# A change to a kernel

A Trainium2 kernel in Tile. Each change is traced through the code before it is run; then its result is given, and at the end why.

## The inputs

From the reference program:

~~~python
D_MODEL = 1024
BATCH = 1
SEQ = 256
DEPTH = 1
DEC_BATCH = 8
DEC_SEQ = 1
PAST_LEN = 1024
PAGE_SIZE = 128
MIX_WIDTH = D_MODEL
H_RET = 8
D_RET = MIX_WIDTH // (2 * H_RET)
H_ATT = 8
D_HEAD = MIX_WIDTH // (2 * H_ATT)
RET_W = H_RET * D_RET
ATT_W = H_ATT * D_HEAD
H_IDX = 8
D_IDX = 64
TOPK_MAX = 256
N_EXPERTS = 32
TOP_K = 4
D_FF = D_MODEL
SWIGLU_LIMIT = 7.0
SWIGLU_ALPHA = 1.702
ROPE_THETA = 10000.0
EPS = 1e-6
CHUNK = 128
Q_BLOCK = 128
IN_COLS = 4 * RET_W + 3 * ATT_W + H_IDX * D_IDX + D_IDX + H_IDX
kernel_name = 'hymba_retention_dsa_moe_adaln_step'
F32 = jnp.float32
_drawn_inputs = setup_inputs
def setup_inputs(seed: int = 0) -> dict:
    key = jax.random.key(seed)
    ks = jax.random.split(key, 32)
    n_pages = PAST_LEN // PAGE_SIZE
    n_used = DEC_BATCH * n_pages
    n_pool = n_used + n_used // 4
    def nrm(k, shape, scale):
        return jax.random.normal(k, shape, F32) * scale
    page_table = jax.random.permutation(ks[0], n_pool)[:n_used].reshape(DEC_BATCH, n_pages).astype(jnp.int32)
    return {
        'x_prompt': nrm(ks[1], (BATCH, SEQ, D_MODEL), 1.0),
        'x_sample': nrm(ks[2], (DEC_BATCH, DEC_SEQ, D_MODEL), 1.0),
        'cache_k': nrm(ks[3], (DEPTH, n_pool, PAGE_SIZE, H_ATT, D_HEAD), 1.0),
        'cache_v': nrm(ks[4], (DEPTH, n_pool, PAGE_SIZE, H_ATT, D_HEAD), 1.0),
        'cache_idx_k': nrm(ks[5], (DEPTH, n_pool, PAGE_SIZE, D_IDX), 1.0),
        'state_ret': nrm(ks[6], (DEPTH, DEC_BATCH, H_RET, D_RET, D_RET), 1.0),
        'page_table': page_table,
        'c_prompt': nrm(ks[7], (BATCH, D_MODEL), 1.0),
        'c_sample': nrm(ks[8], (DEC_BATCH, D_MODEL), 1.0),
        'ada_w': nrm(ks[9], (DEPTH, D_MODEL, 6 * D_MODEL), 0.5 * D_MODEL ** -0.5),
        'ada_b': nrm(ks[10], (DEPTH, 6 * D_MODEL), 0.02),
        'norm1_w': 1.0 + nrm(ks[11], (DEPTH, D_MODEL), 0.02),
        'w_in': nrm(ks[12], (DEPTH, D_MODEL, IN_COLS), D_MODEL ** -0.5),
        'q_norm_w': 1.0 + nrm(ks[13], (DEPTH, D_HEAD), 0.02),
        'k_norm_w': 1.0 + nrm(ks[14], (DEPTH, D_HEAD), 0.02),
        'idx_k_norm_w': 1.0 + nrm(ks[15], (DEPTH, D_IDX), 0.02),
        'ret_gn_w': 1.0 + nrm(ks[16], (DEPTH, RET_W), 0.02),
        'w_out': nrm(ks[17], (DEPTH, MIX_WIDTH, D_MODEL), MIX_WIDTH ** -0.5),
        'norm2_w': 1.0 + nrm(ks[18], (DEPTH, D_MODEL), 0.02),
        'router_w': nrm(ks[19], (DEPTH, D_MODEL, N_EXPERTS), D_MODEL ** -0.5),
        'router_b': nrm(ks[20], (DEPTH, N_EXPERTS), 0.01),
        'w_gate_up': nrm(ks[21], (DEPTH, N_EXPERTS, D_MODEL, 2 * D_FF), D_MODEL ** -0.5),
        'b_gate_up': nrm(ks[22], (DEPTH, N_EXPERTS, 2 * D_FF), 0.01),
        'w_down': nrm(ks[23], (DEPTH, N_EXPERTS, D_FF, D_MODEL), D_FF ** -0.5),
        'b_down': nrm(ks[24], (DEPTH, N_EXPERTS, D_MODEL), 0.01),
    }
def setup_inputs(seed=0):
    import zlib
    import numpy as np
    out = dict(_drawn_inputs(seed))
    spreads = {}
    factors = {'cache_k': 3.323,
     'cache_idx_k': 2.851,
     'q_norm_w': 8.0,
     'k_norm_w': 8.236,
     'idx_k_norm_w': 2.908,
     'ret_gn_w': 7.647,
     'router_b': 9.304,
     'b_gate_up': 28.694,
     'b_down': 35.625,
     'norm2_w': 3.842}
    for name, (base, spread) in spreads.items():
        noise = np.random.default_rng([zlib.crc32(name.encode()), seed]).standard_normal(out[name].shape)
        drawn = base * np.exp(spread * noise) if base else spread * noise
        out[name] = __import__('jax').numpy.asarray(drawn.astype(out[name].dtype))
    for name, factor in factors.items():
        out[name] = (out[name] * factor).astype(out[name].dtype)
    return out
~~~

## The kernel

This version passes the check below. Parts that the changes do not touch are left out, as marked.

~~~python
import math
from contextlib import ExitStack
import numpy as np
import concourse.bass as bass
import concourse.tile as tile
from concourse import mybir
from concourse._compat import with_exitstack
from concourse.masks import make_identity
F32 = mybir.dt.float32
BF16 = mybir.dt.bfloat16
I32 = mybir.dt.int32
AF = mybir.ActivationFunctionType
# ... lines 13 to 15 left out
D = 1024
# ... lines 17 to 19 left out
NE, CAP = 32, 64
# ... lines 21 to 23 left out
RING, RING2 = 4, 10
SPILL_AT = 15
def _consts():
# ... lines 27 to 37 left out
    cp, sp = rot(np.arange(256))
# ... lines 39 to 80 left out
    def pack(d):
        off, o, parts = {}, 0, []
        for k, v in d.items():
            v = np.asarray(v, f).reshape(128, -1)
            off[k] = (o, v.shape[1])
            o += v.shape[1]
# ... lines 87 to 89 left out
@with_exitstack
def hybrid_step(ctx, tc, A, O, KP, KT, DEC, poff, toff, dbg=None, stop=None):
# ... lines 92 to 109 stand in the diff
        wq[0] += 1
        return v
    ident = per.tile([128, 128], F32, name="ident")
    make_identity(nc, ident)
    epsc = per.tile([128, 1], F32, name="epsc")
    V.memset(epsc, EPS)
    ones_b = per.tile([128, 128], BF16, name="ones_b")
    V.memset(ones_b, 1.0)
    kp = per.tile([128, KP.shape[1]], F32, name="kp")
    def P(n, rows=128):
# ... lines 120 to 142 stand in the diff
        return ps.tile([128, 512], F32, name="tr", bufs=2)
    def smp():
        return ps.tile([128, 512], F32, name="sm", bufs=1)
    def thp():
        return ps.tile([128, 512], F32, name="th", bufs=2)
    def t2():
        return b2.tile([128, 512], F32, name="t2")
    def t1():
        return b1.tile([128, 128], F32, name="t1")
    def t8():
        return b8.tile([128, 2048], F32, name="t8")
    def s1():
        return s1p.tile([128, 128], F32, name="s1")
    def s4t():
        return s4.tile([128, D], F32, name="s4")
    def heads(ap, n):
        return ap.rearrange("p (h d) -> p h d", h=n)
    def transpose(out, in_):
        k = in_.shape[0]
        T.transpose(out, in_, ident[:k, :k])
    cr = b4.tile([32, D], F32, name="t4")
    V.memset(cr, 0.0)
    nc.sync.dma_start(cr[0:1, :], A["c_prompt"])
    nc.sync.dma_start(cr[1:9, :], A["c_sample"])
# ... lines 167 to 173 stand in the diff
    V.tensor_copy(cT, pt[:, :256].rearrange("p (a b) -> p a b", a=8))
    def ada_rows(w, cols):
        t = t2()
        G.memset(t, 0.0)
# ... lines 178 to 180 left out
    def ada_part(b, k0, k1, between=None):
# ... lines 182 to 184 left out
        for k in range(k0, k1):
            w = wtile(A["ada_w"][0, 128 * k:128 * k + 128, 2048 * b:2048 * b + 2048], [128, 2048])
            for j in range(4):
                T.matmul(pa[32 * j:32 * j + 32, :], cT[:, k, :], w[:, 512 * j:512 * j + 512],
                         start=(k == k0), stop=(k == k1 - 1))
            if between is not None:
                between(k)
        V.tensor_add(ada[:, b], pa, bias if k0 == 0 else ada[:, b])
# ... lines 193 to 204 stand in the diff
        V.scalar_tensor_tensor(ada[sl, b], ada[sl, b], 1.0, nw[sl], op0=ALU.add, op1=ALU.mult)
    kt_ = prep.tile([128, KT.shape[1]], F32, name="kt")
    def C(n, rows=128):
# ... lines 208 to 215 stand in the diff
            V.memset(x[0:32, 2, :], 0.0)
            nc.sync.dma_start(x[0:8, 2, :], A["x_sample"].rearrange("b t d -> (b t) d"))
            nc.sync.dma_start(x[:, 0:2, :], A["x_prompt"][0].rearrange("(c p) d -> p c d", p=128))
        if k == 3:
            for g in range(4):
                nc.sync.dma_start(pt32[:, g:g + 1], bass.AP(tensor=ptab.tensor, offset=ptab.offset + 16 * g, ap=[[1, 16], [0, 8], [1, 1]]))
# ... lines 222 to 236 left out
    for q in range(4):
        transpose(pt[:, 128 * q:128 * q + 128], ada[:, 0, 128 * q:128 * q + 128])
    V.tensor_copy(AB, pt.rearrange("p (a b) -> p a b", a=4))
    def rms(src, rows, n, scr):
        ss = prep.tile([128, 2], F32, name="rs", bufs=4)
        S.activation(scr, src, AF.Square, accum_out=ss[:rows, 0:1])
        S.activation(ss[:rows, 1:2], ss[:rows, 0:1], AF.Sqrt, bias=epsc[:rows], scale=1.0 / n)
# ... lines 244 to 250 stand in the diff
        xn = b4.tile([128, D], F32, name="t4")
        r = rms(x[:rows, c], rows, D, xn[:rows])
        V.tensor_scalar(xn[:rows], x[:rows, c], r[:rows], None, op0=ALU.mult)
        xns.append(xn)
    for kk in range(4):
# ... lines 256 to 260 left out
        for u in range(2):
            k = 2 * kk + u
            j, q = divmod(k, 4)
            S.activation(hT[:, k, 0:256], pt[:, 256 * u:256 * u + 256], AF.Identity,
                         bias=AB[:, q, 32 * j:32 * j + 1], scale=AB[:, q, 64 + 32 * j:65 + 32 * j])
    G.memset(hT[:, :, 256:288], 0.0)
    pt = trp()
# ... lines 268 to 288 stand in the diff
    def cached_index_keys(g2):
        o = s8.tile([128, 2048], F32, name="s8").rearrange("p (g q m) -> p g q m", g=2, q=8)
        for gg in range(2):
            t = s4t()
            g = 2 * g2 + gg
            G.indirect_dma_start(out=t, out_offset=None, in_=ikv,
# ... lines 295 to 300 left out
        return o
    ik_first = cached_index_keys(0)
# ... lines 303 to 319 stand in the diff
    def rope(out, z, which, c, n, scr):
        rows = z.shape[0]
# ... lines 322 to 331 left out
        rows = z.shape[0]
# ... lines 333 to 362 left out
        return prep.tile([128, 4, 256], F32, name="qkT", bufs=3)
    def rowst():
        return prep.tile([128, 2, 512], F32, name="rows", bufs=3)
# ... lines 366 to 371 left out
    for c in range(3):
        o = pk[:, 128 * c:128 * c + 72] if c < 2 else smk[0:32, :72]
# ... lines 374 to 383 stand in the diff
        rope(o[:, 0:1], z[:, None, :], "idx_k_norm_w", c, 1, t1)
        return o
    for c in range(2):
        z = t1()
        S.activation(z[:, :72], pk[:, 128 * c:128 * c + 72], AF.Copy)
        V.tensor_scalar(iw[:, c], z[:, 64:72], wsc, None, op0=ALU.mult)
# ... lines 390 to 400 left out
    V.tensor_copy(iks[:, :64], o[:, 0])
    iqT = qkt("iqT")
    for c in range(2):
        z, o = t2(), t2()
        S.activation(z, pq[c], AF.Copy)
        rope(heads(o, 8), heads(z, 8), "one", c, 8, t2)
# ... lines 407 to 416 stand in the diff
        V.tensor_copy(heads(sw, 2)[:, 1], iq_s[:, 0])
        pt = thp()
        transpose(pt[:, 0:128], iq_s.rearrange("p e d -> p (e d)"))
        transpose(pt[:, 128:256], sw)
        for e in range(2):
            for f in range(2):
                src = pt[64 * e:64 * e + 64, 128 * f:128 * f + 128].rearrange("p (j t) -> p t j", j=4)[:, 0:8]
                V.tensor_copy(iqx[64 * e:64 * e + 64, :, (e + f) % 2:8:2], src)
        wx = s1()[:32]
        V.memset(wx, 0.0)
        for j in range(4):
# ... lines 428 to 434 stand in the diff
        for g2 in range(2):
            kt = cached_index_keys(g2) if g2 else ik_first
            rl = s4t()
# ... lines 438 to 444 left out
            for c in range(8):
                T.matmul(pcv[:, c, 4 * g2:4 * g2 + 4], rl[:, 128 * c:128 * c + 128], wsel[:, 4 * g2:4 * g2 + 4],
                         start=True, stop=True)
        pt = thp()
        T.matmul(pt[:, :72], C("repT", 32), iks, start=True, stop=True)
        rep = s1()
# ... lines 451 to 457 stand in the diff
        V.tensor_reduce(s2[:, 1], wj[:, 0:8].rearrange("p (j e) -> p e j", e=2), axis=AX.X, op=ALU.add)
        V.scalar_tensor_tensor(s2[:, 0], s2[:, 0], 0.0, s2[:, 1], op0=ALU.max, op1=ALU.mult)
# ... lines 460 to 506 stand in the diff
        cef = ce.rearrange("p c b -> p (c b)")
        pt = thp()
        T.matmul(pt[:, :144], tri_b, cef, start=True, stop=False)
        for d in range(1, 9):
# ... lines 511 to 535 stand in the diff
        V.tensor_scalar(fm[:, 0], fm[:, 0], -BIG, None, op0=ALU.mult)
        pr_ = thp()
        for b in range(8):
            oh = s4.tile([128, 8, 256], BF16, name="s4")
            for c in range(8):
                V.tensor_scalar(oh[:, c], iota_b, pos[:, c, b:b + 1], None, op0=ALU.is_equal)
            for h in range(2):
# ... lines 543 to 551 stand in the diff
    G.memset(mixT[:, :, 256:288], 0.0)
    def normed(col, w, outp, outs):
        pc, sm = zblock(col)
        tt = qkt(w)
        for c in range(2):
            z, o = t2(), t2()
            S.activation(z, pc[c], AF.Copy)
            head_norm(heads(z, 8), 8, t2)
            rope(heads(o, 8), heads(z, 8), w, c, 8, t2)
            if outp is not None:
                G.dma_start(O[outp][0, 0, 128 * c:128 * c + 128].rearrange("t h d -> t (h d)"), o)
            to_T(tt[:, :, 128 * c:128 * c + 128], o)
# ... lines 564 to 570 stand in the diff
        return tt, o
    def sample_rows(n, o):
        dst = O[n].rearrange("l b t h d -> (l b t) (h d)")
        for j in range(4):
            G.dma_start(dst[:, 128 * j:128 * j + 128], o[32 * j:32 * j + 8, :])
# ... lines 576 to 580 left out
        t = t8() if c else b4.tile([128, D], F32, name="t4")
# ... lines 582 to 592 left out
    for c in range(2):
        nk = 128 * (c + 1)
        rl = big(c)
        def put(hs, pv):
# ... lines 597 to 608 stand in the diff
        V.tensor_add(sc, sc, cau[:, 256 - nk:])
        ams.append(sc)
# ... lines 611 to 615 left out
    av = rowst()
# ... lines 617 to 623 stand in the diff
    rk_pc, rk_sm = zblock(512)
    rkT = qkt("rkT")
    kd = rowst()
    for c in range(2):
        z, o = t2(), t2()
        S.activation(z, rk_pc[c], AF.Copy)
        rope(heads(o, 8), heads(z, 8), "eighth", c, 8, t2)
        to_T(rkT[:, :, 128 * c:128 * c + 128], o)
        G.tensor_mul(heads(kd[:, c], 8), heads(o, 8), C("kdec")[:, :, None].to_broadcast([128, 8, 64]))
    z = t1()
    S.activation(z, rk_sm[:, :128], AF.Copy)
# ... lines 635 to 641 stand in the diff
    ck = A["cache_k"].rearrange("l n p h d -> (l n p) (h d)")
    cv = A["cache_v"].rearrange("l n p h d -> (l n p) (h d)")
    def gather(src, b, h):
        t = kgp.tile([128, 512], F32, name="kg")
# ... lines 646 to 659 stand in the diff
                V.tensor_copy(qx[64 * e:64 * e + 64, j, :, 2 * j + e], qkn[64 * e:64 * e + 64, 0, 32 * j + 4 * g2:32 * j + 4 * g2 + 4])
        pS = thp()
        for h in range(2):
            kts = []
            for b in range(4):
                kg = gather(ck, 4 * g2 + b, h)
# ... lines 666 to 671 left out
            for j in range(4):
                for b in range(4):
                    T.matmul(pS[32 * b:32 * b + 32, 128 * h:128 * h + 128], qx[:, j, b, :],
                             kts[b][:, 128 * j:128 * j + 128], start=(j == 0), stop=(j == 3))
        for j in range(4):
            for b in range(4):
# ... lines 678 to 688 stand in the diff
        V.reciprocal(st[:, 2:3], st[:, 1:2])
        V.tensor_scalar(s, s, st[:, 2:3], None, op0=ALU.mult)
        pn = s1()
        V.tensor_scalar(pn, C("pnm")[:, 128 * g2:128 * g2 + 128], s[:, 256:257], None, op0=ALU.mult)
# ... lines 693 to 696 left out
        pT = s2p.tile([128, 512], F32, name="s2")
# ... lines 698 to 705 left out
        om = s2p.tile([128, 512], F32, name="s2")
# ... lines 707 to 719 left out
    def prompt_scores(c):
        nk = 128 * (c + 1)
        s = big(c)
        def put(hs, pv):
            n = pv.shape[1]
# ... lines 725 to 731 stand in the diff
            S.activation(s[:, h, :nk], s[:, h, :nk], AF.Exp, bias=st[:, 0, h:h + 1], scale=0.125, accum_out=st[:, 1, h:h + 1])
        V.reciprocal(st[:, 2], st[:, 1])
        for h in (0, 4):
            V.tensor_mul(s[:, h:h + 4, :nk], s[:, h:h + 4, :nk], st[:, 2, h:h + 4, None].to_broadcast([128, 4, nk]))
# ... lines 736 to 738 left out
        pT = [b4.tile([128, D], F32, name="t4").rearrange("p (h t) -> p h t", h=8) for _ in range(c + 1)]
# ... lines 740 to 783 left out
    S.dma_start(gnw, bass.AP(tensor=a.tensor, offset=a.offset, ap=[[0, 128], [1, 512]]))
# ... lines 785 to 790 left out
        rows = o.shape[0]
# ... lines 792 to 813 left out
    dec = b4.tile([128, D], F32, name="t4").rearrange("p (h i) -> p h i", h=8)
    S.dma_start(dec, DEC.rearrange("p (h i) -> p h i", h=8))
    for c in range(2):
        inn = b4.tile([128, D], F32, name="t4").rearrange("p (h i) -> p h i", h=8)
# ... lines 818 to 827 left out
        else:
# ... lines 829 to 835 left out
            for e in range(2):
                V.tensor_mul(o4[:, e], pb[e][:, :256].rearrange("p (j v) -> p j v", j=4), qd[:, e, :, None].to_broadcast([128, 4, 64]))
            V.tensor_add(o, o, po)
        group_norm(heads(o, 8), heads(rg[:, c], 8), 8, t2)
# ... lines 840 to 846 stand in the diff
    transpose(pt[:, 0:128], rq_s)
# ... lines 848 to 851 left out
    G.memset(qb, 0.0)
# ... lines 853 to 857 left out
    om = s2p.tile([128, 512], F32, name="s2")
# ... lines 859 to 869 left out
    V.tensor_reduce(qs, heads(qk, 2), axis=AX.X, op=ALU.add)
    o = s1()
    kv = s1()
    V.tensor_mul(heads(o, 2), heads(pm[:, :128], 2), C("g1r")[:, :, None].to_broadcast([128, 2, 64]))
    V.tensor_mul(heads(kv, 2), heads(rv_s, 2), qs[:, :, None].to_broadcast([128, 2, 64]))
    V.tensor_add(o, o, kv)
    V.tensor_mul(rg_s, rg_s, gnw_s)
    group_norm(heads(o, 2), heads(rg_s, 2), 2, s1)
# ... lines 878 to 884 stand in the diff
                 C("selt")[:, :, None].to_broadcast([128, 8, 64]))
    for j in range(4):
        S.activation(st_[:, j], st_[:, j], AF.Copy, scale=C("g1s")[:, j:j + 1])
        pv = thp()
        for e in range(2):
            T.matmul(pv[64 * e:64 * e + 64, :], C("ones")[32 * j:32 * j + 32, 0:64], vx[32 * j:32 * j + 32, 512 * e:512 * e + 512],
# ... lines 891 to 895 left out
    if stop == "mixp":
        nc.sync.dma_start(dbg["mixT"], mixT)
        pre.close()
        psx.close()
        return
# ... lines 901 to 906 stand in the diff
    comb = lat.tile([128, 3, NE], F32, name="comb")
    rankm = lat.tile([128, 2, NE], F32, name="rankm")
    cnt = lat.tile([128, NE], F32, name="cnt")
# ... lines 910 to 932 stand in the diff
        if c < 2:
            for n in range(2):
                pc = acc()
                for k in range(8):
                    T.matmul(pc, mixT[:, k, 128 * c:128 * c + 128], wot[k // 2][:, k % 2, 512 * n:512 * n + 512], start=(k == 0), stop=(k == 7))
                t = b4.tile([128, D], F32, name="t4")[:, :512]
                sl = slice(512 * n, 512 * n + 512)
                V.tensor_mul(t, pc, g1b[:, sl])
                V.tensor_add(x[:, c, sl], x[:, c, sl], t)
            return
        sm = smp()
        for k in range(8):
            for j in range(4):
                T.matmul(sm[32 * j:32 * j + 32, :256], mixT[:, k, 256:288], wot[k // 2][:, k % 2, 256 * j:256 * j + 256], start=(k == 0), stop=(k == 7))
        o4 = b4.tile([128, D], F32, name="t4")
        V.tensor_copy(o4[:, :256], sm[:, :256])
# ... lines 949 to 955 stand in the diff
        dst = h2[:, c] if c < 2 else b4.tile([128, D], F32, name="t4")[:8]
# ... lines 957 to 963 stand in the diff
            for k0 in (0, 4):
# ... lines 965 to 967 left out
                S.activation(h2T[:, k0:k0 + 4, 128 * c:128 * c + 128], pt.rearrange("p (k t) -> p k t", k=4), AF.Copy)
# ... lines 969 to 973 left out
    def router(c):
        rows = 128 if c < 2 else 8
# ... lines 976 to 980 left out
        m8 = prep.tile([128, 8], F32, name="m8", bufs=2)
# ... lines 982 to 1016 left out
    V.tensor_copy(cnt, pr[:, 96:128])
    V.tensor_reduce(cmax, cnt, axis=AX.X, op=ALU.max)
# ... lines 1019 to 1040 stand in the diff
        px = pm_.tile([128, 512], F32, name="px").rearrange("p (k t) -> p k t", k=8)
        for k in range(8):
            for c in range(2):
                T.matmul(px[:, k, 8:64], h2[:, c, 128 * k:128 * k + 128], oh[:, c], start=(c == 0), stop=(c == 1))
# ... lines 1045 to 1065 left out
        V.tensor_scalar(hb[0], hb[0], 7.0, None, op0=ALU.min)
        S.activation(sg, hb[0], AF.Sigmoid, scale=1.702)
        V.tensor_scalar(hb[1], hb[1], 7.0, -7.0, op0=ALU.min, op1=ALU.max)
        V.scalar_tensor_tensor(hb[1], hb[1], 1.0, hb[0], op0=ALU.add, op1=ALU.mult)
        V.tensor_mul(sg, sg, hb[1])
        at = sg.rearrange("p (q j t) -> p q j t", q=4, j=2)
        py = pm_.tile([128, 512], F32, name="py")
# ... lines 1073 to 1079 stand in the diff
            transpose(pt[:, 128 * c:128 * c + 128], og[:, c])
        gT = mp.tile([128, 256], F32, name="gT")
        V.tensor_copy(gT, pt[:, :256])
        if first:
            V.tensor_scalar(accs, ys, gsc, None, op0=ALU.mult)
        elif gsc is not None:
            V.scalar_tensor_tensor(accs, ys, gsc, accs, op0=ALU.mult, op1=ALU.add)
        for c in range(2):
# ... lines 1088 to 1090 left out
            for n in range(2):
                sl = slice(512 * n, 512 * n + 512)
# ... lines 1093 to 1097 left out
    def spill():
        n = CAP - 8
        with tc.If(nc.values_load(cmi[0:1, 0:1], min_val=0, max_val=256) > n):
# ... lines 1101 to 1105 left out
            with tc.For_i(0, -(-256 // n) - 1, 1):
# ... lines 1107 to 1110 left out
                with tc.For_i(0, NE, 1) as ev:
                    left = nc.values_load(ci[0:1, bass.ds(ev, 1)], min_val=0, max_val=256)
                    with tc.If(left > 0):
# ... lines 1114 to 1118 left out
                        gt_ = [wtile(wgu[bass.ds(ev, 1), 128 * k:128 * k + 128, :], [128, 2048]) for k in range(8)]
                        dn_ = [wtile(wdn[bass.ds(ev, 1), 256 * k:256 * k + 256, :].rearrange("o (k p) n -> p (o k) n", p=128), [128, 2, D])
                               for k in range(4)]
# ... lines 1122 to 1129 stand in the diff
            transpose(pt[:32, 128 * c:128 * c + 128], comb[:, c])
        T.matmul(pt[:32, 256:384], comb[:32, 2], P("s64", 32), start=True, stop=True)
        V.tensor_copy(cT2, pt[:32, :384].rearrange("p (c t) -> p c t", c=3))
        for c in range(2):
            for n in range(2):
                sl = slice(512 * n, 512 * n + 512)
                pz = pm_.tile([128, 512], F32, name=f"pz{n}")
                T.matmul(pz, cT2[:, c], bd[:, sl], start=True, stop=True)
                V.tensor_add(accp[:, c, sl], accp[:, c, sl], pz)
        py = pm_.tile([128, 512], F32, name="py")
# ... lines 1140 to 1151 stand in the diff
        expert(lambda k: gt_[k], lambda k: dn_[k // 2][:, k % 2], e,
               lambda b: biasT[:, 8 * b:8 * b + 8, e],
               lambda c: rankm[:, c, e:e + 1], lambda c: comb[:, c, e:e + 1], gs[:, e:e + 1], first=(e == 0))
        if e == 1:
# ... lines 1156 to 1165 stand in the diff
    V.tensor_mul(accs, accs, g2s)
    V.tensor_add(xs2, xs2, accs)
    ys_out = O["y_sample"].rearrange("b t d -> (b t) d")
    for n in range(2):
        nc.sync.dma_start(ys_out[:, 512 * n:512 * n + 512], xs2[64 * n:64 * n + 8])
# ... lines 1171 to 1174 left out
def build(nc, inputs, debug=(), stop=None):
    arrays, A, O = {}, {}, {}
    for n, a in inputs.items():
        a = np.ascontiguousarray(a)
        arrays[f"in_{n}"] = a
        A[n] = nc.dram_tensor(f"in_{n}", a.shape, mybir.dt.from_np(a.dtype), kind="ExternalInput").ap()
# ... lines 1181 to 1185 left out
    for s, n in _OUTS:
        O[n] = nc.dram_tensor(f"out_{n}", s, F32, kind="ExternalOutput").ap()
    dbg = {n: nc.dram_tensor(f"dbg_{n}", s, F32, kind="ExternalOutput").ap() for n, s in debug}
    with tile.TileContext(nc) as tc:
        hybrid_step(tc, A, O, KP, KT, DEC, poff, toff, dbg=dbg, stop=stop)
# ... lines 1191 to 1198 left out
~~~

## The check

Each version is built for the chip and then run in the instruction-level simulator with its race detector on. The run must end, and the outputs must be finite and agree with the reference within bounds. A version can fail by a data race, a semaphore race, a deadlock, NaN or inf, wrong values, a read of memory that it has not written, or a refusal by the build. The simulator fills memory that was never written with NaN and refuses most reads of bytes that still belong to an earlier tile. Tile gives a tile its slot at its first write; tiles of one tag take their slots in the order in which the code first writes them, while other ready work may be reordered; a deadlock over slots is found when the kernel is built.

## Change 1, to the kernel above

~~~diff
--- before.py
+++ after.py
@@ -92,18 +92,20 @@
     nc = tc.nc
     dbg = dbg or {}
     V, S, G, T = nc.vector, nc.scalar, nc.gpsimd, nc.tensor
-    def pool(name, bufs=1, space=None):
+    def pool(name, bufs=1, space=None, side=None):
         kw = {} if space is None else {"space": space}
+        if side is not None:
+            kw["side"] = side
         return tc.tile_pool(name=name, bufs=bufs, reuse_waits="tile", **kw)
     ringp = ctx.enter_context(pool("ring", RING))
     per = ctx.enter_context(pool("per"))
     drp = ctx.enter_context(pool("dram", 1, bass.MemoryType.DRAM))
     rings = [ringp] * RING
     wq = [0]
-    def wtile(src, shape):
+    def wtile(src, shape, rows=128):
         w = rings[wq[0] % len(rings)].tile([128, 2048], F32, name="w")
         n = int(np.prod(shape[1:]))
-        v = w[:, :n]
+        v = w[:rows, :n]
         if len(shape) == 3:
             v = v.rearrange("p (a b) -> p a b", a=shape[1])
         nc.sync.dma_start(v, src)
@@ -120,23 +122,24 @@
         o, w = poff[n]
         return kp[:rows, o:o + w]
     x = per.tile([128, 3, D], F32, name="x")
-    ada = per.tile([128, 3, 512], F32, name="ada")
     mixT = per.tile([128, 8, 288], F32, name="mixT")
     biasT = per.tile([128, 16, NE], F32, name="biasT")
     tri_b = per.tile([128, 128], BF16, name="tri_b")
     psx = ExitStack()
     ps = psx.enter_context(pool("ps", 1, PSUM))
     pre = ExitStack()
+    s8 = pre.enter_context(pool("s8", 1))
+    s4 = pre.enter_context(pool("s4", 2))
+    kgp = pre.enter_context(pool("kgp", 5))
+    pe = pre.enter_context(pool("pe"))
     prep = pre.enter_context(pool("pre"))
     b8 = pre.enter_context(pool("b8", 1))
     b4 = pre.enter_context(pool("b4", 4))
     b2 = pre.enter_context(pool("b2", 5))
     b1 = pre.enter_context(pool("b1", 4))
-    s8 = pre.enter_context(pool("s8", 1))
-    s4 = pre.enter_context(pool("s4", 2))
     s2p = pre.enter_context(pool("s2p", 2))
     s1p = pre.enter_context(pool("s1p", 5))
-    kgp = pre.enter_context(pool("kgp", 5))
+    ada = prep.tile([128, 3, 512], F32, name="ada")
     def acc():
         return ps.tile([128, 512], F32, name="acc", bufs=3)
     def trp():
@@ -167,7 +170,7 @@
     sg = b4.tile([32, D], F32, name="t4")
     S.activation(sg, cr, AF.Sigmoid)
     V.tensor_mul(sg, sg, cr)
-    cT = prep.tile([128, 8, 32], F32, name="cT")
+    cT = pe.tile([128, 8, 32], F32, name="cT")
     pt = trp()
     for k in range(8):
         transpose(pt[:, 32 * k:32 * k + 32], sg[:, 128 * k:128 * k + 128])
@@ -193,12 +196,12 @@
     adad = drp.tile([2, 128, 512], F32, name="adad")
     def ada_rows_out(b):
         nc.sync.dma_start(adad[b - 1], ada[:, b])
-    def ada_prompt(out, b, j):
-        nc.sync.dma_start(out.rearrange("p (n d) -> p n d", n=2),
-                          adad[b - 1].rearrange("(j r) d -> r j d", r=32)[0:1, j:j + 2, :].to_broadcast([128, 2, 512]))
-    def ada_sample(out, b, j):
-        nc.sync.dma_start(out.rearrange("p (n d) -> p n d", n=2),
-                          adad[b - 1].rearrange("(j r) d -> r j d", r=32)[1:9, j:j + 2, :])
+    def ada_prompt(q, out, b, j):
+        q.dma_start(out.rearrange("p (n d) -> p n d", n=2),
+                    adad[b - 1].rearrange("(j r) d -> r j d", r=32)[0:1, j:j + 2, :].to_broadcast([128, 2, 512]))
+    def ada_sample(q, out, b, j):
+        q.dma_start(out.rearrange("p (n d) -> p n d", n=2),
+                    adad[b - 1].rearrange("(j r) d -> r j d", r=32)[1:9, j:j + 2, :])
     def fold(b, w, j0):
         sl = slice(32 * j0, 32 * j0 + 64)
         nw = ada_rows(A[w], [(j0, 0), (j0 + 1, 512)])
@@ -208,8 +211,8 @@
         o, w = toff[n]
         return kt_[:rows, o:o + w]
     ptab = A["page_table"]
-    pt32 = prep.tile([128, 4], I32, name="pt32")
-    ptb = prep.tile([128, 64], I32, name="ptb")
+    pt32 = pe.tile([128, 4], I32, name="pt32")
+    ptb = pe.tile([128, 64], I32, name="ptb")
     bgr = t8()[:NE]
     def early_loads(k):
         if k == 1:
@@ -244,7 +247,7 @@
         r = prep.tile([128, 1], F32, name="rr", bufs=4)
         V.reciprocal(r[:rows], ss[:rows, 1:2])
         return r
-    hT = prep.tile([128, 8, 288], F32, name="hT")
+    hT = pe.tile([128, 8, 288], F32, name="hT")
     xns = []
     for c in range(3):
         rows = 128 if c < 2 else 32
@@ -268,21 +271,21 @@
     for k in range(8):
         transpose(pt[:, 32 * k:32 * k + 32], xns[2][:32, 128 * k:128 * k + 128])
     pv = pt[:, :256].rearrange("p (j q t) -> p q j t", j=2, q=4)
-    tm = prep.tile([128, 4, 2, 8], F32, name="tm")
+    tm = pe.tile([128, 4, 2, 8], F32, name="tm")
     Av = AB.rearrange("p q (h j r) -> p h q j r", h=2, j=2)
     hs = hT[:, :, 256:264].rearrange("p (j q) t -> p q j t", j=2)
     for j in range(2):
         V.tensor_mul(tm[:, :, j], pv[:, :, j, 0:8], Av[:, 1, :, j, 1:9])
         V.tensor_add(hs[:, :, j], tm[:, :, j], Av[:, 0, :, j, 1:9])
-    ptf = prep.tile([128, 4], F32, name="ptf")
+    ptf = pe.tile([128, 4], F32, name="ptf")
     V.tensor_copy(ptf, pt32)
     V.tensor_scalar(ptf, ptf, 8.0, C("kg8"), op0=ALU.mult, op1=ALU.add)
-    gidx = prep.tile([128, 4], I32, name="gidx")
+    gidx = pe.tile([128, 4], I32, name="gidx")
     V.tensor_copy(gidx, ptf)
-    pay = prep.tile([128, 64, 2], BF16, name="pay")
+    pay = pe.tile([128, 64, 2], BF16, name="pay")
     G.tensor_copy(pay[:, :, 0], ptb)
     G.tensor_copy(pay[:, :, 1], C("pidx").to_broadcast([128, 64]))
-    iota_b = prep.tile([128, 256], BF16, name="iota_b")
+    iota_b = pe.tile([128, 256], BF16, name="iota_b")
     G.tensor_copy(iota_b, C("iota256"))
     G.tensor_copy(tri_b, C("tri"))
     ikv = A["cache_idx_k"][0].rearrange("n (g k) d -> (n g) (k d)", g=8)
@@ -303,17 +306,17 @@
     cosv = C("cos").rearrange("p (c d) -> p c d", c=3)
     sinv = C("sin").rearrange("p (c d) -> p c d", c=3)
     tab = {"one": (cosv, sinv)}
-    nw = prep.tile([128, 3, 64], F32, name="nw")
+    nw = pe.tile([128, 3, 64], F32, name="nw")
     for n, w in enumerate(("q_norm_w", "k_norm_w", "idx_k_norm_w")):
         a = A[w]
         S.dma_start(nw[:, n], bass.AP(tensor=a.tensor, offset=a.offset, ap=[[0, 128], [1, 64]]))
-        tc_, ts_ = prep.tile([128, 3, 64], F32, name="tc", bufs=4), prep.tile([128, 3, 64], F32, name="ts", bufs=4)
+        tc_, ts_ = pe.tile([128, 3, 64], F32, name="tc", bufs=4), pe.tile([128, 3, 64], F32, name="ts", bufs=4)
         bc = lambda ap, k: ap[:, None, :].to_broadcast([128, 3, k])
         G.tensor_mul(tc_, cosv, bc(nw[:, n], 64))
         G.tensor_mul(ts_[:, :, 0:32], sinv[:, :, 0:32], bc(nw[:, n, 32:64], 32))
         G.tensor_mul(ts_[:, :, 32:64], sinv[:, :, 32:64], bc(nw[:, n, 0:32], 32))
         tab[w] = (tc_, ts_)
-    tc_, ts_ = prep.tile([128, 3, 64], F32, name="tc", bufs=4), prep.tile([128, 3, 64], F32, name="ts", bufs=4)
+    tc_, ts_ = pe.tile([128, 3, 64], F32, name="tc", bufs=4), pe.tile([128, 3, 64], F32, name="ts", bufs=4)
     G.tensor_scalar(tc_, cosv, 0.125, None, op0=ALU.mult)
     G.tensor_scalar(ts_, sinv, 0.125, None, op0=ALU.mult)
     tab["eighth"] = (tc_, ts_)
@@ -374,10 +377,10 @@
         for k in range(8):
             T.matmul(o, hT[:, k, 128 * c:128 * c + (128 if c < 2 else 32)], wi[k // 3][:, k % 3, 512:584], start=(k == 0), stop=(k == 7))
     pq, smq = zmm([(w[:, :, 0:512], 3 * i) for i, w in enumerate(wi)], 512)
-    ikT = prep.tile([128, 256], F32, name="ikT")
-    iw = prep.tile([128, 2, 8], F32, name="iw")
+    ikT = pe.tile([128, 256], F32, name="ikT")
+    iw = pe.tile([128, 2, 8], F32, name="iw")
     wsc = 8.0 ** -0.5 * 64.0 ** -0.5
-    iks = prep.tile([32, 72], F32, name="iks")
+    iks = pe.tile([32, 72], F32, name="iks")
     def ik_rows(z, rows, c):
         o = t1()[:rows, :].rearrange("p (e d) -> p e d", e=2)
         head_norm(z[:, None, :], 1, t1)
@@ -407,10 +410,10 @@
         to_T(iqT[:, :, 128 * c:128 * c + 128], o)
     iq_s0 = t1()
     S.activation(iq_s0, smq[:, :128], AF.Copy)
-    iq_s = prep.tile([128, 2, 64], F32, name="iq_s")
+    iq_s = pe.tile([128, 2, 64], F32, name="iq_s")
     rope(iq_s, heads(iq_s0, 2), "one", 2, 2, t1)
     def sample_index():
-        iqx = prep.tile([128, 8, 32], F32, name="iqx")
+        iqx = pe.tile([128, 8, 32], F32, name="iqx")
         G.memset(iqx, 0.0)
         sw = s1()
         V.tensor_copy(heads(sw, 2)[:, 0], iq_s[:, 1])
@@ -428,7 +431,7 @@
             V.tensor_scalar(wx[:, 32 * j:32 * j + 8], iks[:, 64:72], C("xm", 32)[:, j:j + 1], None, op0=ALU.mult)
         pt = thp()
         transpose(pt[:, 0:32], wx)
-        wsel = prep.tile([128, 8], F32, name="wsel")
+        wsel = pe.tile([128, 8], F32, name="wsel")
         V.tensor_copy(wsel, pt[:, 0:8])
         psc = thp()
         pcv = psc[:, :72].rearrange("p (c b) -> p c b", c=9)
@@ -451,7 +454,7 @@
         V.tensor_copy(rep[:, :72], pt[:, :72])
         pr = s1()
         V.tensor_mul(heads(pr, 2), iq_s, rep[:, None, 0:64].to_broadcast([128, 2, 64]))
-        s2 = prep.tile([128, 3, 2], F32, name="s2")
+        s2 = pe.tile([128, 3, 2], F32, name="s2")
         V.tensor_reduce(s2[:, 0], heads(pr, 2), axis=AX.X, op=ALU.add)
         wj = s1()
         V.tensor_mul(wj[:, 0:8], rep[:, 64:72], C("hsel"))
@@ -460,47 +463,47 @@
         V.tensor_reduce(s2[:, 2, 0:1], s2[:, 0], axis=AX.X, op=ALU.add)
         V.tensor_scalar(wj[:, 8:16], C("selt"), s2[:, 2, 0:1], None, op0=ALU.mult)
         T.matmul(pcv[:, 8], C("e0"), wj[:, 8:16], start=True, stop=True)
-        raw = prep.tile([128, 9, 8], F32, name="raw")
+        raw = pe.tile([128, 9, 8], F32, name="raw")
         V.tensor_copy(raw, pcv)
-        sp = prep.tile([128, 9, 8], F32, name="spd")
+        sp = pe.tile([128, 9, 8], F32, name="spd")
         V.tensor_copy(sp[:, 0:8], raw[:, 0:8])
         V.tensor_scalar(sp[:, 8], raw[:, 8], C("padc"), None, op0=ALU.add)
         def count(s, thr, n):
-            ge = prep.tile([128, 3, 9, 8], BF16, name="ge", bufs=2)
+            ge = pe.tile([128, 3, 9, 8], BF16, name="ge", bufs=2)
             if thr is None:
                 V.tensor_scalar(ge[:, 0], s, 0.0, None, op0=ALU.is_ge)
             else:
                 V.tensor_tensor(ge, s[:, None].to_broadcast([128, 3, 9, 8]), thr[:, :, None, :].to_broadcast([128, 3, 9, 8]), op=ALU.is_ge)
             pt = thp()
             T.matmul(pt[:, :72 * n], ones_b, ge.rearrange("p i c b -> p (i c b)")[:, :72 * n], start=True, stop=True)
-            c = prep.tile([128, 3, 8], F32, name="cnt", bufs=2)
+            c = pe.tile([128, 3, 8], F32, name="cnt", bufs=2)
             V.tensor_reduce(c[:, :n], pt[:, :72 * n].rearrange("p (i c b) -> p i b c", i=n, c=9), axis=AX.X, op=ALU.add)
             return c
         n = count(sp, None, 1)
-        sig = prep.tile([128, 8], F32, name="sig")
-        k2 = prep.tile([128, 8], F32, name="k2")
+        sig = pe.tile([128, 8], F32, name="sig")
+        k2 = pe.tile([128, 8], F32, name="k2")
         V.tensor_scalar(sig, n[:, 0], float(KTOP_S), None, op0=ALU.is_ge)
         V.tensor_scalar(k2, sig, float(2 * KTOP_S - PAST - 2), float(PAST + 2 - KTOP_S), op0=ALU.mult, op1=ALU.add)
         V.tensor_scalar(sig, sig, 2.0, -1.0, op0=ALU.mult, op1=ALU.add)
-        sg_ = prep.tile([128, 9, 8], F32, name="sgn")
+        sg_ = pe.tile([128, 9, 8], F32, name="sgn")
         V.tensor_mul(sg_, raw, sig[:, None, :].to_broadcast([128, 9, 8]))
         V.tensor_scalar(sg_[:, 8], sg_[:, 8], C("padc"), None, op0=ALU.add)
         offs = C("offs").rearrange("p (t i) -> p t i", i=3).bitcast(I32)
-        pref = prep.tile([128, 8], I32, name="pref")
+        pref = pe.tile([128, 8], I32, name="pref")
         V.memset(pref, 0)
         for t in range(16):
             bit = 30 - 2 * t
-            cand = prep.tile([128, 3, 8], I32, name="cand", bufs=2)
+            cand = pe.tile([128, 3, 8], I32, name="cand", bufs=2)
             V.tensor_tensor(cand, offs[:, t, :, None].to_broadcast([128, 3, 8]), pref[:, None, :].to_broadcast([128, 3, 8]), op=ALU.bitwise_or)
             n = count(sg_, cand.bitcast(F32), 3)
             V.tensor_tensor(n, n, k2[:, None, :].to_broadcast([128, 3, 8]), op=ALU.is_ge)
-            up = prep.tile([128, 8], I32, name="up", bufs=2)
+            up = pe.tile([128, 8], I32, name="up", bufs=2)
             with nc.allow_low_precision("counts up to 3"):
                 V.tensor_reduce(up, n.rearrange("p i b -> p b i"), axis=AX.X, op=ALU.add)
             V.scalar_tensor_tensor(pref, up, bit, pref, op0=ALU.logical_shift_left, op1=ALU.bitwise_or)
-        thr = prep.tile([128, 8], F32, name="thr")
+        thr = pe.tile([128, 8], F32, name="thr")
         V.tensor_mul(thr, pref.bitcast(F32), sig)
-        ce = prep.tile([128, 9, 16], BF16, name="ce")
+        ce = pe.tile([128, 9, 16], BF16, name="ce")
         tb = thr[:, None, :].to_broadcast([128, 9, 8])
         V.tensor_tensor(ce[:, :, 0:8], sp, tb, op=ALU.is_gt)
         V.tensor_tensor(ce[:, :, 8:16], sp, tb, op=ALU.is_equal)
@@ -511,25 +514,25 @@
             T.matmul(pt[:, 16 * d:144], ones_b, cef[:, :144 - 16 * d], start=False, stop=(d == 8))
         for c in range(9):
             T.matmul(pt[:, 144:160], ones_b, cef[:, 16 * c:16 * c + 16], start=(c == 0), stop=(c == 8))
-        px = prep.tile([128, 10, 16], F32, name="px")
+        px = pe.tile([128, 10, 16], F32, name="px")
         V.tensor_copy(px, pt[:, :160].rearrange("p (c b) -> p c b", c=10))
-        need = prep.tile([128, 8], F32, name="need")
+        need = pe.tile([128, 8], F32, name="need")
         V.tensor_scalar(need, px[:, 9, 0:8], -1.0, float(KTOP_S), op0=ALU.mult, op1=ALU.add)
         nb = need[:, None, :].to_broadcast([128, 9, 8])
-        sel = prep.tile([128, 9, 8], BF16, name="sel")
-        es = prep.tile([128, 9, 8], F32, name="es")
+        sel = pe.tile([128, 9, 8], BF16, name="sel")
+        es = pe.tile([128, 9, 8], F32, name="es")
         V.tensor_tensor(es, px[:, 0:9, 8:16], nb, op=ALU.is_lt)
         V.tensor_mul(es, es, ce[:, :, 8:16])
         V.tensor_add(sel, es, ce[:, :, 0:8])
-        pos = prep.tile([128, 9, 8], F32, name="pos")
+        pos = pe.tile([128, 9, 8], F32, name="pos")
         V.tensor_tensor(pos, px[:, 0:9, 8:16], nb, op=ALU.min)
         V.tensor_add(pos, pos, px[:, 0:9, 0:8])
         V.scalar_tensor_tensor(pos, pos, 1.0, sel, op0=ALU.add, op1=ALU.mult)
         V.tensor_scalar(pos, pos, -1.0, None, op0=ALU.add)
         pt = thp()
         T.matmul(pt[:, 0:8], ones_b, sel[:, 8], start=True, stop=True)
-        fl = prep.tile([128, 2, 8], F32, name="fl")
-        fm = prep.tile([128, 2, 2], F32, name="fm")
+        fl = pe.tile([128, 2, 8], F32, name="fl")
+        fm = pe.tile([128, 2, 2], F32, name="fm")
         V.tensor_mul(fl, pt[:, None, 0:8].to_broadcast([128, 2, 8]), C("bg").rearrange("p (g b) -> p g b", g=2))
         V.tensor_reduce(fm[:, 0], fl, axis=AX.X, op=ALU.add)
         V.tensor_scalar(fm[:, 1], fm[:, 0], BIG, -BIG, op0=ALU.mult, op1=ALU.add)
@@ -543,9 +546,9 @@
                 o = 4 * b + 2 * h
                 for c in range(8):
                     T.matmul(pr_[:, o:o + 2], oh[:, c, 128 * h:128 * h + 128], pay[:, 8 * b + c, :], start=(c == 0), stop=(c == 7))
-        rw = prep.tile([128, 16, 2], F32, name="rw")
+        rw = pe.tile([128, 16, 2], F32, name="rw")
         V.tensor_copy(rw, pr_[:, :32].rearrange("p (s e) -> p s e", e=2))
-        rowi = prep.tile([128, 16], I32, name="rowi")
+        rowi = pe.tile([128, 16], I32, name="rowi")
         V.scalar_tensor_tensor(rowi, rw[:, :, 0], float(PAGE), rw[:, :, 1], op0=ALU.mult, op1=ALU.add)
         return rowi, fm
     rowi, fmask = sample_index()
@@ -564,7 +567,7 @@
         z = t1()
         S.activation(z, sm[:, :128], AF.Copy)
         head_norm(heads(z, 2), 2, t1)
-        o = prep.tile([128, 128], F32, name=w + "s")
+        o = pe.tile([128, 128], F32, name=w + "s")
         rope(heads(o, 2), heads(z, 2), w, 2, 2, t1)
         if outs is not None:
             sample_rows(outs, o)
@@ -597,12 +600,12 @@
             S.activation(rl[:, hs, :nk], pv, AF.Relu)
         qk_banks(nk, lambda h: (iqT[64 * (h % 2):64 * (h % 2) + 64, h // 2, 128 * c:128 * c + 128],
                                 ikT[64 * (h % 2):64 * (h % 2) + 64, 0:nk]), put)
-        sc = prep.tile([128, 256], F32, name="sc", bufs=2)[:, :nk]
+        sc = pe.tile([128, 256], F32, name="sc", bufs=2)[:, :nk]
         V.scalar_tensor_tensor(sc, rl[:, 0, :nk], iw[:, c, 0:1], cau[:, 256 - nk:], op0=ALU.mult, op1=ALU.add)
         for h in range(1, 8):
             V.scalar_tensor_tensor(sc, rl[:, h, :nk], iw[:, c, h:h + 1], sc, op0=ALU.mult, op1=ALU.add)
         for r in range(KTOP_P // 8):
-            m8 = prep.tile([128, 8], F32, name="m8", bufs=2)
+            m8 = pe.tile([128, 8], F32, name="m8", bufs=2)
             V.max(m8, sc)
             V.match_replace(sc, m8, sc, PADV)
         V.tensor_scalar(sc, sc, -2.0e38, -BIG, op0=ALU.is_gt, op1=ALU.mult)
@@ -617,7 +620,7 @@
     for c in range(2):
         S.activation(av[:, c], pc[c], AF.Copy)
         G.dma_start(O["v_prompt"][0, 0, 128 * c:128 * c + 128].rearrange("t h d -> t (h d)"), av[:, c])
-    av_s = prep.tile([128, 128], F32, name="av_s")
+    av_s = pe.tile([128, 128], F32, name="av_s")
     V.tensor_copy(av_s, sm[:, :128])
     sample_rows("v_sample", av_s)
     ada_part(2, 0, 3)
@@ -635,7 +638,7 @@
     rk_s = prep.tile([128, 128], F32, name="rk_s")
     rope(heads(rk_s, 2), heads(z, 2), "eighth", 2, 2, t1)
     def expand(rows):
-        o = prep.tile([128, 512], F32, name="av_x")
+        o = pe.tile([128, 512], F32, name="av_x")
         V.tensor_mul(o.rearrange("p (j d) -> p j d", j=4), rows[:, None, :].to_broadcast([128, 4, 128]),
                      C("selg")[:, :, None].to_broadcast([128, 4, 128]))
         return o
@@ -646,14 +649,14 @@
         G.indirect_dma_start(out=t, out_offset=None, in_=src,
                              in_offset=bass.IndirectOffsetOnAxis(ap=rowi[:, 2 * b + h:2 * b + h + 1], axis=0))
         return t
-    qkn = prep.tile([128, 2, 128], F32, name="qkn")
+    qkn = pe.tile([128, 2, 128], F32, name="qkn")
     pt = thp()
     transpose(pt[:, 0:128], aq_s)
     transpose(pt[:, 128:256], ak_s)
     V.tensor_copy(qkn, pt[:, :256].rearrange("p (a b) -> p a b", a=2))
     av_x = expand(av_s)
     def sample_attention(g2):
-        qx = prep.tile([128, 4, 4, 32], F32, name="qx")
+        qx = pe.tile([128, 4, 4, 32], F32, name="qx")
         G.memset(qx, 0.0)
         for e in range(2):
             for j in range(4):
@@ -678,11 +681,11 @@
                 t = 4 * g2 + b
                 T.matmul(pS[32 * b:32 * b + 32, 256:257], qx[:, j, b, :], qkn[:, 1, 32 * j + t:32 * j + t + 1],
                          start=(j == 0), stop=(j == 3))
-        s = prep.tile([128, 257], F32, name="ss_")
+        s = pe.tile([128, 257], F32, name="ss_")
         V.tensor_copy(s, pS[:, :257])
         V.tensor_scalar(s[:, 255:256], s[:, 255:256], fmask[:, 0, g2:g2 + 1], None, op0=ALU.add)
         V.tensor_scalar(s[:, 256:257], s[:, 256:257], fmask[:, 1, g2:g2 + 1], None, op0=ALU.add)
-        st = prep.tile([128, 3], F32, name="sst", bufs=2)
+        st = pe.tile([128, 3], F32, name="sst", bufs=2)
         V.tensor_reduce(st[:, 0:1], s, axis=AX.X, op=ALU.max)
         V.tensor_scalar(st[:, 0:1], st[:, 0:1], -0.125, None, op0=ALU.mult)
         S.activation(s, s, AF.Exp, bias=st[:, 0:1], scale=0.125, accum_out=st[:, 1:2])
@@ -725,7 +728,7 @@
             V.tensor_add(s[:, hs, :nk], pv, ams[c][:, None, :].to_broadcast([128, n, nk]))
         qk_banks(nk, lambda h: (aqT[64 * (h % 2):64 * (h % 2) + 64, h // 2, 128 * c:128 * c + 128],
                                 akT[64 * (h % 2):64 * (h % 2) + 64, h // 2, 0:nk]), put)
-        st = prep.tile([128, 3, 8], F32, name="st", bufs=2)
+        st = pe.tile([128, 3, 8], F32, name="st", bufs=2)
         V.tensor_reduce(st[:, 0], s[:, :, :nk], axis=AX.X, op=ALU.max)
         V.tensor_scalar(st[:, 0], st[:, 0], -0.125, None, op0=ALU.mult)
         for h in range(8):
@@ -840,7 +843,7 @@
         to_T(mixT[:, 0:4, 128 * c:128 * c + 128], o)
     def state_ap(a, j):
         return bass.AP(tensor=a.tensor, offset=a.offset + j * 8192, ap=[[64, 128], [32768, 8], [1, 64]])
-    st_ = s8.tile([128, 2048], F32, name="s8").rearrange("p (j b v) -> p j b v", j=4, b=8)
+    st_ = t8().rearrange("p (j b v) -> p j b v", j=4, b=8)
     for j in range(4):
         S.dma_start(st_[:, j], state_ap(A["state_ret"], j))
     pt = thp()
@@ -878,7 +881,7 @@
     pt = thp()
     transpose(pt[:, 0:128], o)
     V.tensor_copy(mixT[:, 0:4, 256:264], pt[:, :128].rearrange("p (j t) -> p j t", j=4)[:, :, 0:8])
-    vx = s4t()
+    vx = b4.tile([128, D], F32, name="t4")
     V.tensor_mul(vx.rearrange("p (e t v) -> p e t v", e=2, t=8)[:, 0], rv_s[:, None, 0:64].to_broadcast([128, 8, 64]),
                  C("selt")[:, :, None].to_broadcast([128, 8, 64]))
     V.tensor_mul(vx.rearrange("p (e t v) -> p e t v", e=2, t=8)[:, 1], rv_s[:, None, 64:128].to_broadcast([128, 8, 64]),
@@ -901,6 +904,7 @@
     wo = A["w_out"][0].rearrange("(k p) n -> p k n", p=128)
     wot = [wtile(wo[:, 2 * k:2 * k + 2, :], [128, 2, D]) for k in range(4)]
     pre.close()
+    ring2 = ctx.enter_context(pool("ring2", RING2))
     lat = ctx.enter_context(pool("lat"))
     h2 = lat.tile([128, 2, D], F32, name="h2")
     h2Ts = lat.tile([128, 8, 8], F32, name="h2Ts")
@@ -910,23 +914,22 @@
     cmax = lat.tile([128, 1], F32, name="cmax")
     cmi = lat.tile([128, 1], I32, name="cmi")
     gs = lat.tile([128, NE], F32, name="gs")
-    ring2 = ctx.enter_context(pool("ring2", RING2))
     rings[:] = [ring2] * RING2 + [ringp] * RING
     wq[0] = 0
     pre = ExitStack()
-    prep = pre.enter_context(pool("pre3"))
-    b4 = pre.enter_context(pool("b43", 4))
+    prep = pre.enter_context(pool("pre3", 1, side="right"))
+    b4 = pre.enter_context(pool("b43", 4, side="right"))
     g1b, shb, scb = [prep.tile([128, D], F32, name=n) for n in ("g1b", "shb", "scb")]
-    srows = prep.tile([8, 3, D], F32, name="srows")
-    for i, (t, b, j) in enumerate(((g1b, 1, 0), (shb, 1, 2), (scb, 2, 0))):
-        ada_sample(srows[:, i], b, j)
-        ada_prompt(t, b, j)
+    g1s, shs, scs = [b4.tile([128, D], F32, name="t4")[:8] for _ in range(3)]
+    for p_, s_, b, j in ((g1b, g1s, 1, 0), (shb, shs, 1, 2), (scb, scs, 2, 0)):
+        ada_sample(G, s_, b, j)
+        ada_prompt(G, p_, b, j)
     rw_ = prep.tile([128, 8, NE], F32, name="rw_")
     S.dma_start(rw_, A["router_w"][0].rearrange("(k p) e -> p k e", p=128))
     rb = prep.tile([128, NE], F32, name="rb")
     a = A["router_b"]
     S.dma_start(rb, bass.AP(tensor=a.tensor, offset=a.offset, ap=[[0, 128], [1, NE]]))
-    h2T = prep.tile([128, 8, 256], F32, name="h2T")
+    h2T = mixT
     selb = prep.tile([128, 3, NE], BF16, name="selb")
     G.memset(comb, 0.0)
     def out_proj(c):
@@ -949,7 +952,7 @@
         t = b4.tile([128, D], F32, name="t4")[:8]
         for j in range(4):
             S.dma_start(t[:, 256 * j:256 * j + 256], o4[32 * j:32 * j + 8, :256])
-        V.tensor_mul(t, t, srows[:, 0])
+        V.tensor_mul(t, t, g1s)
         V.tensor_add(x[:8, 2], x[:8, 2], t)
     def norm2(c):
         rows = 128 if c < 2 else 8
@@ -957,7 +960,7 @@
         r = rms(x[:rows, c], rows, D, dst)
         for n in range(2):
             sl = slice(512 * n, 512 * n + 512)
-            sc_, sh_ = (scb[:, sl], shb[:, sl]) if c < 2 else (srows[:, 2, sl], srows[:, 1, sl])
+            sc_, sh_ = (scb[:, sl], shb[:, sl]) if c < 2 else (scs[:, sl], shs[:, sl])
             V.scalar_tensor_tensor(dst[:, sl], x[:rows, c, sl], r[:rows], sc_, op0=ALU.mult, op1=ALU.mult)
             V.tensor_add(dst[:, sl], dst[:, sl], sh_)
         if c < 2:
@@ -1019,22 +1022,19 @@
     V.tensor_copy(cmi, cmax)
     pre.close()
     psx.close()
-    late = ctx.enter_context(pool("late"))
-    mp = ctx.enter_context(pool("moe", 2))
+    late = ctx.enter_context(pool("late", 1, side="right"))
+    mp = ctx.enter_context(pool("moe", 1, side="right"))
     pm_ = ctx.enter_context(pool("pm", 1, PSUM))
     iota2 = P("iota2")
     accp = late.tile([128, 2, D], F32, name="accp")
-    g2b = late.tile([128, D], F32, name="g2b")
-    xs2 = late.tile([128, 512], F32, name="xs2")
-    g2s = late.tile([128, 512], F32, name="g2s")
     mx2 = per.tile([128, 8, 288], F32, name="mixT").rearrange("p a b -> p (a b)")
     xgs = [mx2[:, 512 * i:512 * i + 512].rearrange("p (k t) -> p k t", k=8) for i in range(2)]
     accs = mx2[:, 1024:1536]
     for t in xgs:
         V.tensor_copy(t[:, :, 0:8], h2Ts)
     def expert(wg, wd, i, bias, rank, gate, gsc, first=False):
-        oh = mp.tile([128, 2, 56], F32, name="oh")
-        og = mp.tile([128, 2, 128], F32, name="og")
+        oh = mp.tile([128, 2, 56], F32, name="oh", bufs=2)
+        og = mp.tile([128, 2, 128], F32, name="og", bufs=2)
         for c in range(2):
             G.tensor_scalar(oh[:, c], iota2[:, 8:64], rank(c), None, op0=ALU.is_equal)
             G.tensor_scalar(og[:, c], iota2, rank(c), gate(c), op0=ALU.is_equal, op1=ALU.mult)
@@ -1073,7 +1073,7 @@
         for k in range(8):
             for n in range(2):
                 T.matmul(py[64 * n:64 * n + 64, :], at[:, k % 4, k // 4, :], wd(k)[:, 512 * n:512 * n + 512], start=(k == 0), stop=(k == 7))
-        ys = mp.tile([128, 512], F32, name="ys")
+        ys = mp.tile([128, 512], F32, name="ys", bufs=2)
         S.activation(ys, py, AF.Copy)
         pt = pm_.tile([128, 512], F32, name="pt", bufs=2)
         for c in range(2):
@@ -1122,8 +1122,7 @@
                         expert(lambda k: gt_[k], lambda k: dn_[k // 2][:, k % 2], 0, lambda b: bcol[:, 8 * b:8 * b + 8],
                                lambda c: col[:, c:c + 1], lambda c: col[:, 2 + c:3 + c], None)
     def output_bias():
-        bd = mp.tile([NE, D], F32, name="bd", bufs=1)
-        S.dma_start(bd, A["b_down"][0])
+        bd = wtile(A["b_down"][0], [128, D], NE)
         cT2 = mp.tile([32, 3, 128], F32, name="cT2", bufs=1)
         pt = pm_.tile([128, 512], F32, name="pt", bufs=2)
         for c in range(2):
@@ -1140,12 +1139,6 @@
         for n in range(2):
             T.matmul(py[64 * n:64 * n + 64, :], cT2[:, 2, 0:64], bd[:, 512 * n:512 * n + 512], start=True, stop=True)
         V.tensor_add(accs, accs, py)
-        ada_prompt(g2b, 2, 2)
-        V.memset(g2s, 0.0)
-        V.memset(xs2, 0.0)
-        for n in range(2):
-            S.dma_start(g2s[64 * n:64 * n + 8], adad[1, 32 * (2 + n) + 1:32 * (2 + n) + 9, :])
-            S.dma_start(xs2[64 * n:64 * n + 8], x[:8, 2, 512 * n:512 * n + 512])
     for e in range(NE):
         gt_ = [wtile(wgu[e, 128 * k:128 * k + 128, :], [128, 2048]) for k in range(8)]
         dn_ = [wtile(wdn[e].rearrange("(k p) n -> p k n", p=128)[:, 2 * k:2 * k + 2], [128, 2, D]) for k in range(4)]
@@ -1156,10 +1149,17 @@
             output_bias()
         if e == SPILL_AT:
             spill()
+    g2 = rings[wq[0] % len(rings)].tile([128, 2048], F32, name="w")
+    g2b, g2s, xs2 = g2[:, :D], g2[:, D:D + 512], g2[:, D + 512:]
+    ada_prompt(nc.sync, g2b, 2, 2)
+    V.memset(g2[:, D:], 0.0)
+    for n in range(2):
+        nc.sync.dma_start(g2s[64 * n:64 * n + 8], adad[1, 32 * (2 + n) + 1:32 * (2 + n) + 9, :])
+        nc.sync.dma_start(xs2[64 * n:64 * n + 8], x[:8, 2, 512 * n:512 * n + 512])
     for c in range(2):
         for n in range(2):
             sl = slice(512 * n, 512 * n + 512)
-            t = mp.tile([128, 512], F32, name="ys")
+            t = mp.tile([128, 512], F32, name="ys", bufs=2)
             V.tensor_mul(t, accp[:, c, sl], g2b[:, sl])
             V.tensor_add(x[:, c, sl], x[:, c, sl], t)
         nc.sync.dma_start(O["y_prompt"][0, 128 * c:128 * c + 128], x[:, c])
~~~

### Trace

1. Hunks in order.
 - `pool` gains `side`; `wtile` gains `rows`, giving `w[:rows, :n]`.
 - `ada` moves from `per` to the pre-phase pool `pre`. Pools s8, s4 and kgp open earlier, and a new pool `pe` is opened.
 - cT, pt32, ptb, hT, tm, ptf, gidx, pay, iota_b, nw, tc/ts, ikT, iw, iks, iq_s, all of `sample_index`, the `w + "s"` tiles, sc, m8, av_s, av_x, qkn, qx, ss_, sst and st move to `pe`.
 - `ada_prompt` and `ada_sample` take a queue argument.
 - `st_` moves from tag s8 to `t8()`; `vx` moves from s4 to b4's tag t4.
 - `ring2` opens before `lat`; `pre3` and `b43` open on the right side.
 - `srows` [8,3,1024] is removed. g1s, shs and scs take its place, drawn from `b43`, tag t4, which has 4 slots.
 - `h2T` becomes `mixT`.
 - `late` and `moe` go to the right. `moe` has 1 buffer by default, with oh, og and ys at 2.
 - `bd` is loaded through `wtile`. g2b, g2s and xs2 become views of one ring tile filled after the expert loop.

2. `wtile(A["b_down"][0], [128, D], NE)`: n = 1024, so v = `w[:32, :1024]` and the source is [32,1024]. The shapes agree. The matmul reads `cT2[:, c]`, 32 partitions by 128, against `bd[:, sl]`, 32 by 512, so K = 32 on both. Rows 32 to 127 of the slot are not read. This closes.

3. `ada` in `prep`: is it read after `pre.close()`? The later readers take `adad`, a DRAM tile from `drp`, through `ada_prompt` and `ada_sample` or directly. The printed uses of `ada` itself are `ada_part`, `fold`, the AB transposes and `ada_rows_out`. `ada_part(2, 0, 3)` comes before the close. No printed read comes after it. The left-out lines could hold the last `ada_rows_out(2)`, but that call existed before and is unchanged. This closes on the printed lines.

4. Tags moved to `pe`: each explicit `bufs` is carried over. tc and ts have four tiles each (three in the loop and "eighth") with `bufs=4`. ge, cnt, cand, up, m8, sc, sst and st keep 2. `router` still draws its m8 from `prep`, which is `pre3` by then, with `bufs=2`. No tag loses a slot in this move.

5. `st_ = t8()...`: b8 has one slot. The printed earlier users are bgr and `t8() if c`, the two c = 1 tiles of `big` (`rl` and `s`). `st_` is first written by `S.dma_start(st_[:, j], ...)` and is live to the last state output. Does anything between take t8? Lines 848 to 857 create `qb` and are left out, so this cannot be settled here. Nothing printed takes t8 in between.

6. `vx` in b4, which has 4 slots: the earlier t4 tiles are `dec` and two `inn`, and their printed use is in the prompt retention loop. Nothing printed holds them past it. This closes as far as the lines go.

7. `h2T = mixT`: can norm2 overwrite columns before out_proj reads them? `out_proj(c)` reads `mixT[:, k, 128*c:128*c+128]` and updates `x[:, c, sl]`; norm2(c) reads that `x` and writes `h2T[:, k0:k0+4, 128*c:128*c+128]`. For c = 0 that is columns 0 to 127, and for c = 1 it is 128 to 255. The sample reads 256 to 287, which norm2 never writes through `h2T`. Each chunk overwrites only what its own projection has consumed, and the tracked write-after-read covers it. The second `per.tile(..., name="mixT")` is written after the routers in code, so it takes the slot once the routers' reads are done. This closes.

8. Slots of `b43`. `b4 = pre.enter_context(pool("b43", 4, side="right"))` gives tag t4 four slots. List the tiles in code order:
 - g1s: first written by `ada_sample(G, s_, b, j)`. Slot A.
 - shs: the same. Slot B.
 - scs: the same. Slot C.
 - The projection temporaries `t = b4.tile(...)[:, :512]` for c < 2. One slot, D, is left, and each t is released after `V.tensor_add(x[:, c, sl], x[:, c, sl], t)`. These four tiles pass through D one after another.

9. Now `out_proj(2)`. `o4 = b4.tile([128, D], F32, name="t4")` is first written by `V.tensor_copy(o4[:, :256], sm[:, :256])`, which takes D. Next comes `t = b4.tile([128, D], F32, name="t4")[:8]`, first written by `S.dma_start(t[:, 256 * j:256 * j + 256], o4[32 * j:32 * j + 8, :256])`. It needs a fifth slot at that write.

10. Can any of A to D be free by then?
 - D (o4) is read by that same DMA and by the three after it for j = 1, 2, 3, so it is released only after t is written.
 - A (g1s) is read by `V.tensor_mul(t, t, g1s)`, which needs t written.
 - B and C (shs, scs) are read in `norm2(2)` through `(scs[:, sl], shs[:, sl])`. That reads `dst`, computed from `x[:rows, c, sl]`, and x[:8, 2] gets its projection in `V.tensor_add(x[:8, 2], x[:8, 2], t)`, which needs t. norm2's own `dst` is also a later t4 tile: `b4.tile([128, D], F32, name="t4")[:8]`.
 All four holders wait on t and t waits on a holder, so this is a cycle.

11. Could call order rescue it? The calls of out_proj and norm2 are left out. Running out_proj(2) first still leaves g1s, shs, scs, o4 and t, five tiles in four slots. If norm2(2) were called before out_proj(2), it would normalise x without the projection, which contradicts the passing kernel's function. Reordering ready work does not help either: tiles of one tag are first written in code order, so t cannot go ahead of the three modulation rows. In the old code `srows` lay in `prep`, leaving four slots for o4, t and dst; the count agrees with its passing.

12. Is something refused earlier? The right-side phase loses 12 KiB of srows and 8 KiB of h2T per partition, so pressure falls there. The DMA operands are SBUF and DRAM. The [8, 2, 512] views of g1s match the `[1:9, j:j + 2, :]` source. No printed line is illegal.

13. Remaining places. `g2 = rings[wq[0] % len(rings)].tile(...)` is the last ring tile. `V.memset(g2[:, D:], 0.0)` precedes the row DMAs, and `ada_prompt` fills `g2[:, :D]`, so every read is of written bytes. `moe` at one buffer: tags in lines 1045 to 1065 are left out, so hb's names are not judged. gT is short-lived, so one slot costs only overlap.

14. Weighing: steps 5 and 13 leave only unseen lines. Steps 8 to 11 give a slot cycle on every schedule: five simultaneously live t4 tiles in `b43`, with t in the sample branch of `out_proj` never getting a slot. The builder meets it while allocating slots, before any simulation. The forecast is a deadlock found at build.

Verdict before the run: it deadlocks (chance of passing: 3 in 100).

### Result

The version deadlocked.

~~~text
DeadlockException: Deadlock detected!
Tile w_3116 (needed by I-3117, InstDMACopy from kernel.py::111) is waiting for a slot of tag 'w' (without tag= or offset=, a tile's tag is its name) of pool 'ring' (bufs=4); all of that tag's slots are held by w_2789, w_2791, w_2793, w_2795.
Tile t4_2881 (needed by I-2882, InstDMACopy from kernel.py::954) is waiting for a slot of tag 't4' (without tag= or offset=, a tile's tag is its name) of pool 'b43' (bufs=4); all of that tag's slots are held by t4_2831, t4_2832, t4_2833, t4_2879.
Tile acc_2965 (needed by I-2966, InstMatmult from kernel.py::940) is waiting for a slot of tag 'acc' (without tag= or offset=, a tile's tag is its name) of pool 'ps' (bufs=3); all of that tag's slots are held by acc_2888, acc_2900, acc_2953.
Tile w_3242 (needed by I-3243, InstDMACopy from kernel.py::111) is waiting for a slot of tag 'w' (without tag= or offset=, a tile's tag is its name) of pool 'ring2' (bufs=10); all of that tag's slots are held by w_3096, w_3098, w_3100, w_3102, w_3104, w_3106, w_3108, w_3110, w_3112, w_3114.
If the tiles on a line above must be live at the same time, raise bufs= for their tag or give some of them another tag.
  line 1196, in kernel: arrays = build(nc, inputs)
  line 1189, in build: with tile.TileContext(nc) as tc:
~~~

## Trying a fix

Steps 8 to 10 found it: t4_2831, t4_2832 and t4_2833 are g1s, shs and scs, t4_2879 is o4, and t4_2881 is the sample t at line 954. The acc and w waits follow. Three more b43 slots leave four for the working tiles.

~~~diff
--- before.py
+++ after.py
@@ -919,5 +919,5 @@
     pre = ExitStack()
     prep = pre.enter_context(pool("pre3", 1, side="right"))
-    b4 = pre.enter_context(pool("b43", 4, side="right"))
+    b4 = pre.enter_context(pool("b43", 7, side="right"))
     g1b, shb, scb = [prep.tile([128, D], F32, name=n) for n in ("g1b", "shb", "scb")]
     g1s, shs, scs = [b4.tile([128, D], F32, name="t4")[:8] for _ in range(3)]
~~~

With three slots for the modulation rows, four remain for o4, t and dst, the number the passing kernel had. The addition is 12 KiB per partition, which srows used; h2T and ada still save 8 and 6 KiB, so this phase should fit. The remaining risk is a second fault that the build had not reached, likely in the single-buffered moe tags of left-out lines or the reused t8 slot. Chance of passing: 80 in 100.

The patched version passed the check.

The run confirms that seven slots end the slot cycle and that neither the `moe` tags nor the `t8` slot hides a second fault under the check; the patched version was not run on a chip. The patch cures the fault and adds no order. It gives up a saving of the change: `b43` grows by the 12 KiB per partition that dropping `srows` freed. The three rows could instead be tiles of `prep` under names of their own. Whether fewer than seven slots would do was not tested.

## Why change 1 failed

The rule comes from the message: tiles of one tag that must be live at the same time need a slot each. A slot is freed only after the last use of its tile, so a tile whose last use depends on the waiting tile can never make room for it. Before the change `srows` sat in `prep`, so on the sample path only `o4` and `t`, and then `dst`, drew on `t4`.

On a chip. The build stops while the instructions are being ordered, so no program exists and nothing reaches a chip.

The trace in hindsight. Steps 8 to 11 decided it, and the result settles step 11's doubt about the left-out calls.

Step 8 is false in "These four tiles pass through D one after another" before `o4`. The waiting `acc_2965` and its holders are all numbered after `t4_2881`, so the prompt projections follow the sample branch. The cycle does not depend on this.

Step 5 is false in "Lines 848 to 857 create `qb` and are left out": line 852, `G.memset(qb, 0.0)`, is printed. It takes no `t8` tile.

Step 6 is false in "the earlier t4 tiles are `dec` and two `inn`": `cr`, `sg`, three `xn` and the `pT` tiles also use that tag.

Steps 3, 5, 6 and 13 rested partly on left-out lines, and the pass of the patched version shows no fault there under the check.

To carry over. When tiles with long lives move into a pool tag that temporaries share, count the temporary and every tile of the tag that already holds a slot and cannot reach its last use before the temporary is written. That count must not exceed `bufs`.
